# Start-up reordering of the first FFN block (split W0 and x loads, PE warm-up), semaphore reuse, and retuned convolution and pool schedules in the mixer

A Trainium2 kernel in raw Bass, reviewed for correctness before it was run.

## The reference

~~~python
import jax, jax.numpy as jnp
from jax import lax
import numpy as np
D_MODEL = 1024
BATCH = 1
SEQ = 1024
DEPTH = 1
D_FF = 2816
GLA_HEADS = 4
GLA_DK = D_MODEL // 2
GLA_DV = D_MODEL
GLA_HK = GLA_DK // GLA_HEADS
GLA_HV = GLA_DV // GLA_HEADS
GLA_GATE_RANK = 16
GLA_GATE_NORMALIZER = 16.0
GLA_CHUNK = 64
CONV_DIM = D_MODEL
CONV_WIDTH = 31
SPLIT_SIZES = (GLA_DK, GLA_DK, GLA_DV, GLA_GATE_RANK, GLA_DV, 2 * CONV_DIM, 2 * D_MODEL)
SPLIT_POINTS = tuple(int(s) for s in np.cumsum(SPLIT_SIZES)[:-1])
MIX_IN_WIDTH = int(sum(SPLIT_SIZES))
EPS = 1e-6
kernel_name = "hybrid_gla_conformer_conv_macaron"
def rms_norm(x, g):
    x32 = x.astype(jnp.float32)
    y = x32 * lax.rsqrt(jnp.mean(x32 * x32, axis=-1, keepdims=True) + EPS)
    return y.astype(x.dtype) * g
def layer_norm(x, g, b):
    x32 = x.astype(jnp.float32)
    mu = jnp.mean(x32, axis=-1, keepdims=True)
    var = jnp.mean(jnp.square(x32 - mu), axis=-1, keepdims=True)
    return ((x32 - mu) * lax.rsqrt(var + EPS)).astype(x.dtype) * g + b
def swiglu_ffn(h, w_in, w_out):
    gate, up = jnp.split(h @ w_in, 2, axis=-1)
    return (jax.nn.silu(gate) * up) @ w_out
def gla_chunked(q, k, v, log_a):
    B, S, H, HK = q.shape
    HV = v.shape[-1]
    n = S // GLA_CHUNK
    def to_chunks(t):
        return t.reshape(B, n, GLA_CHUNK, H, t.shape[-1]).transpose(1, 0, 3, 2, 4)
    qc, kc, vc = to_chunks(q), to_chunks(k), to_chunks(v)
    bc = jnp.cumsum(to_chunks(log_a), axis=-2)
    causal = jnp.tril(jnp.ones((GLA_CHUNK, GLA_CHUNK), dtype=bool))[:, :, None]
    def step(state, inp):
        q_, k_, v_, b_ = inp
        diff = b_[..., :, None, :] - b_[..., None, :, :]
        decay = jnp.exp(jnp.where(causal, diff, -jnp.inf))
        attn = jnp.einsum('bhik,bhjk,bhijk->bhij', q_, k_, decay)
        o = jnp.einsum('bhij,bhjv->bhiv', attn, v_) + jnp.einsum('bhik,bhkv->bhiv', q_ * jnp.exp(b_), state)
        b_last = b_[..., -1:, :]
        k_dec = k_ * jnp.exp(b_last - b_)
        state = jnp.exp(b_last[..., 0, :])[..., None] * state + jnp.einsum('bhjk,bhjv->bhkv', k_dec, v_)
        return state, o
    state0 = jnp.zeros((B, H, HK, HV), jnp.float32)
    _, o = lax.scan(step, state0, (qc, kc, vc, bc))
    return o.transpose(1, 0, 3, 2, 4).reshape(B, S, H, HV)
def causal_depthwise_conv(u, w, b):
    y = lax.conv_general_dilated(
        u, w[:, None, :].astype(u.dtype), window_strides=(1,), padding=((CONV_WIDTH - 1, 0),),
        dimension_numbers=('NWC', 'WIO', 'NWC'), feature_group_count=u.shape[-1])
    return y + b
def token_mixer(h, w_mix_in, gla_w_gate_up, gla_b_gate, gla_norm_g, gla_w_proj,
                conv_dw_w, conv_dw_b, conv_ln_g, conv_ln_b, conv_w_proj, w_mix_out):
    B, S, _ = h.shape
    z = h @ w_mix_in
    q, k, v, g_lr, og, cu, gates = jnp.split(z, SPLIT_POINTS, axis=-1)
    q = q.reshape(B, S, GLA_HEADS, GLA_HK).astype(jnp.float32) * (GLA_HK ** -0.5)
    k = k.reshape(B, S, GLA_HEADS, GLA_HK).astype(jnp.float32)
    v = v.reshape(B, S, GLA_HEADS, GLA_HV).astype(jnp.float32)
    gate_logit = (g_lr @ gla_w_gate_up + gla_b_gate).astype(jnp.float32)
    log_a = (jax.nn.log_sigmoid(gate_logit) / GLA_GATE_NORMALIZER).reshape(B, S, GLA_HEADS, GLA_HK)
    o = gla_chunked(q, k, v, log_a)
    o = rms_norm(o, gla_norm_g.astype(jnp.float32)).reshape(B, S, GLA_DV).astype(h.dtype)
    y_gla = (o * jax.nn.silu(og)) @ gla_w_proj
    ua, ub = jnp.split(cu, 2, axis=-1)
    u = ua * jax.nn.sigmoid(ub)
    u = causal_depthwise_conv(u, conv_dw_w, conv_dw_b)
    u = jax.nn.silu(layer_norm(u, conv_ln_g, conv_ln_b))
    y_conv = u @ conv_w_proj
    gate_a, gate_b = jnp.split(jax.nn.sigmoid(gates), 2, axis=-1)
    return (gate_a * y_gla + gate_b * y_conv) @ w_mix_out
def setup_inputs(seed: int = 0) -> dict:
    key = jax.random.key(seed)
    ks = jax.random.split(key, 24)
    f32 = jnp.float32
    L = DEPTH
    def nrm(k, shape, scale):
        return jax.random.normal(k, shape, f32) * scale
    def gain(k, shape):
        return 1.0 + 0.05 * jax.random.normal(k, shape, f32)
    return {
        "x": jax.random.normal(ks[0], (BATCH, SEQ, D_MODEL), f32),
        "ffn1_pre_g": gain(ks[1], (L, D_MODEL)),
        "ffn1_w_in": nrm(ks[2], (L, D_MODEL, 2 * D_FF), D_MODEL ** -0.5),
        "ffn1_w_out": nrm(ks[3], (L, D_FF, D_MODEL), D_FF ** -0.5),
        "ffn1_post_g": gain(ks[4], (L, D_MODEL)),
        "mix_pre_g": gain(ks[5], (L, D_MODEL)),
        "w_mix_in": nrm(ks[6], (L, D_MODEL, MIX_IN_WIDTH), D_MODEL ** -0.5),
        "gla_w_gate_up": nrm(ks[7], (L, GLA_GATE_RANK, GLA_DK), GLA_GATE_RANK ** -0.5),
        "gla_b_gate": nrm(ks[8], (L, GLA_DK), 0.1),
        "gla_norm_g": gain(ks[9], (L, GLA_HV)),
        "gla_w_proj": nrm(ks[10], (L, GLA_DV, D_MODEL), GLA_DV ** -0.5),
        "conv_dw_w": nrm(ks[11], (L, CONV_WIDTH, CONV_DIM), CONV_WIDTH ** -0.5),
        "conv_dw_b": nrm(ks[12], (L, CONV_DIM), 0.02),
        "conv_ln_g": gain(ks[13], (L, CONV_DIM)),
        "conv_ln_b": nrm(ks[14], (L, CONV_DIM), 0.02),
        "conv_w_proj": nrm(ks[15], (L, CONV_DIM, D_MODEL), CONV_DIM ** -0.5),
        "w_mix_out": nrm(ks[16], (L, D_MODEL, D_MODEL), D_MODEL ** -0.5),
        "mix_post_g": gain(ks[17], (L, D_MODEL)),
        "ffn2_pre_g": gain(ks[18], (L, D_MODEL)),
        "ffn2_w_in": nrm(ks[19], (L, D_MODEL, 2 * D_FF), D_MODEL ** -0.5),
        "ffn2_w_out": nrm(ks[20], (L, D_FF, D_MODEL), D_FF ** -0.5),
        "ffn2_post_g": gain(ks[21], (L, D_MODEL)),
    }
def reference(x, ffn1_pre_g, ffn1_w_in, ffn1_w_out, ffn1_post_g,
              mix_pre_g, w_mix_in, gla_w_gate_up, gla_b_gate, gla_norm_g, gla_w_proj,
              conv_dw_w, conv_dw_b, conv_ln_g, conv_ln_b, conv_w_proj, w_mix_out, mix_post_g,
              ffn2_pre_g, ffn2_w_in, ffn2_w_out, ffn2_post_g):
    for l in range(DEPTH):
        f = swiglu_ffn(rms_norm(x, ffn1_pre_g[l]), ffn1_w_in[l], ffn1_w_out[l])
        x = x + 0.5 * rms_norm(f, ffn1_post_g[l])
        m = token_mixer(rms_norm(x, mix_pre_g[l]), w_mix_in[l], gla_w_gate_up[l], gla_b_gate[l],
                        gla_norm_g[l], gla_w_proj[l], conv_dw_w[l], conv_dw_b[l], conv_ln_g[l],
                        conv_ln_b[l], conv_w_proj[l], w_mix_out[l])
        x = x + rms_norm(m, mix_post_g[l])
        f = swiglu_ffn(rms_norm(x, ffn2_pre_g[l]), ffn2_w_in[l], ffn2_w_out[l])
        x = x + 0.5 * rms_norm(f, ffn2_post_g[l])
    return x
_drawn_inputs = setup_inputs
def setup_inputs(seed=0):
    import zlib
    import numpy as np
    out = dict(_drawn_inputs(seed))
    spreads = {}
    factors = {'conv_dw_b': 2.878, 'conv_ln_b': 5.617, 'ffn2_post_g': 3.473}
    for name, (base, spread) in spreads.items():
        noise = np.random.default_rng([zlib.crc32(name.encode()), seed]).standard_normal(out[name].shape)
        drawn = base * np.exp(spread * noise) if base else spread * noise
        out[name] = __import__('jax').numpy.asarray(drawn.astype(out[name].dtype))
    for name, factor in factors.items():
        out[name] = (out[name] * factor).astype(out[name].dtype)
    return out
~~~

## The kernel before

This version passed the check below.

Parts that the change does not touch are left out, as marked.

~~~python
import concourse.bass as bass
from concourse import mybir
from contextlib import ExitStack
D, SEQ, DFF = 1024, 1024, 2816
HEADS, DK, DV, RANK = 4, 128, 256, 16
TAPS = 31
EPS = 1e-6
P = 128
KT = D // P
TT = SEQ // P
HALF = SEQ // 2
FB = DFF // P
C_Q, C_K, C_V = 0, HEADS * DK, 2 * HEADS * DK
C_LR = C_V + HEADS * DV
C_OG = C_LR + RANK
C_UA = C_OG + D
C_UB = C_UA + D
C_GA = C_UB + D
C_GB = C_GA + D
V_FFN1, V_MIX, V_FFN2, V_CB, V_LG, V_LB, V_BG, V_GN = 0, 8, 16, 24, 32, 40, 48, 52
VROWS = 54
PAIRS = (("C", 2), ("G", 0), ("C", 3), ("G", 1), ("G", 2), ("C", 4), ("G", 3), ("C", 5), ("G", 4), ("C", 6),
         ("G", 5), ("C", 7), ("G", 6))
NP = len(PAIRS)
MIX_FORM = {"P1": "A11", "P2": "A12", "P6": "S2", "P5": "S1", "P7": "S3", "P4": "A22", "P3": "S4"}
S_HEAD = 0
S_PAIR = 3
S_B = S_PAIR + NP
J_QK, J_V, J_OG = range(3)
S_G7 = S_B + 3 * HEADS
S_GP = S_G7 + 1
S_CP = S_GP + 4
S_END = S_CP + 4
U_X = 0
U_B = 6
U_G7 = U_B + 6 * HEADS
U_GP = U_G7 + 2
U_CP = U_GP + 8
U_END = U_CP + 8
G_N1A = 0
G_N1B = G_N1A + 4
G_HEAD = G_N1B + 4
G_LN = G_HEAD + 16 * HEADS
G_CP = G_LN + 4
H_LG, H_KT, H_LV, H_DIAG, H_ST, H_O, H_OT = -1, 0, 1, 8, 10, 12, 14
# ... lines 46 to 77 left out
LAST = ("P1", "P4", "P6", "P2", "P7", "P3", "P5")
# ... lines 79 to 90 left out
        if t and PAIRS[t - 1][0] == "G":
            here.append((t - 1, "C12"))
        if (j, name) in here:
            return n + here.index((j, name)) + 1
        n += len(here)
LANDED, FIRST_0 = 16, 2
PADS_0, TM_HI_0, U_MUL_0, T_STEP_0, C11_0, C12_0, C22_0 = 2, 2 * KT, 2, 2 * KT - 2, 4, 3, 2
C_PLACE = (0, 1, 0, 1, 1, 2, 2)
CONV_A = ((5, 0, 0), (5, 1, 5), (5, 1, 5), (5, 1, 5), (5, 1, 5), (5, 1, 5), (2, 1, 6), (5, 1, 5), (5, 1, 5), (5, 1, 5),
          (5, 1, 5), (5, 1, 5))
CONV_P = (6, 5, 3, 3)
CONV_B = ((14, 4, 6, 12, 0, 0, 16), (6, 3, 5, 18, 4, 4, 10))
def conv_before(h, n):
    return sum(CONV_P) + sum(sum(CONV_B[x > 0]) for x in range(h)) + sum(CONV_B[h > 0][:n])
def c_landed(c):
# ... lines 106 to 118 left out
PRODUCTS = {"P1": ("A11", "B11", "X"), "P2": ("A12", "B21", "X"), "P3": ("S4", "B22", "W"), "P4": ("A22", "T4", "X"),
            "P5": ("S1", "T1", "Z"), "P6": ("S2", "T2", "Y"), "P7": ("S3", "T3", "Y")}
ORDER = ("P1", "P6", "P5", "P2", "P7", "P3", "P4")
SLOTS = [PRODUCTS[p][0] for p in ORDER]
SUMS = ("S1", "S3", "S2", "S4")
FILLS = ("B11", "B21", "B12", "B22", "T1", "T2", "T3", "T4")
FRONT_P = (["G00", "U00", "G01", "U01", "G10", "U10", "G11", "U11"],
           ["G00", "P1", "U00", "P2", "G01", "U01", "P5", "P6", "P3", "P7", "P4"])
FRONT_W0 = [("A11", "A11"), ("A12", "A12"), ("A21", "S3"), ("A22", "A22")]
FRONT_W = [("A11", 0, "A11", None), ("A12", 0, "A12", None), ("A11", 1, "S2", None), ("A21", 0, "S3", None),
           ("A22", 0, "A22", None), ("A12", 1, "S4", None), ("S1", 1, "S1", None), ("S2", 1, "S2", "P1"),
           ("S4", 1, "S4", "P2"), ("S3", 1, "S3", "U01"), ("A22", 1, "A22", "U01")]
TAKES = ("U2", "U4", "C11", "U3", "C22", "C12", "C21")
FRONT_T = ["C11", "U2", "U4", "C12", "U3", "C22", "C21"]
N_H, N_X = 2 * FB, 32
P_BASE = (0, 7 * FB - 6, 14 * FB - 9)
W_BASE = (0, 7 * FB - 10, 14 * FB - 13)
T_BASE = (0, 7 * FB - 14, 14 * FB - 21)
S_BASE = (0, 4 * FB - 8)
C_BASE = (0, FB - 2)
O_EXTRA = 16
NM = FB // 2
OUT_ORDER = ("P1", "P6", "P5", "P7", "P4", "P3", "P2")
N_L = len(OUT_ORDER) * NM
F_A22, F_A12, F_A11, F_S1, F_S2, F_S3, F_S4 = range(1, 8)
OUT_FORM = {"P1": F_A11, "P6": F_S2, "P5": F_S1, "P7": F_S3, "P4": F_A22, "P3": F_S4, "P2": F_A12}
OUT_RAW = {"P1": (0, 0), "P6": (1, 1), "P5": None, "P7": (1, 1), "P4": (1, 0), "P3": (1, 1), "P2": (1, 0)}
SUMMED = ("P1", "P6", "P7", "P4")
TAIL = {"P2": 4}
DRAINED = {"P1": 0, "P6": 4, "P5": 8, "P7": 12, "P4": 20, "P3": 24, "P2": 28}
N_TSUM, N_OUT, N_DRAIN = len(SUMMED) * NM, 4 * len(OUT_ORDER), 32
RAWS, SETS = 4, 4
N_FREED = sum(NM - TAIL.get(p, 1) for p in OUT_ORDER)
# ... lines 152 to 173 left out
    return 16 * (n * sum(mine) + sum(count(x) for x in range(l % RAWS, l + 1, RAWS)))
def summed(n, l):
    name, m = out_step(l)
    return N_TSUM * n + NM * SUMMED.index(name) + m + 1
def whole_steps(l):
    return sum(1 for x in range(l) if x % NM < NM - TAIL.get(OUT_ORDER[x // NM], 1))
CPLACE = [0, 1, 2, 5, 6, 7, 3, 4]
GP_KS = list(range(KT))
OT_EARLY = KT - 2
CT_KS = [7, 3, 0, 1, 2, 4, 5, 6]
OUT_KS = [0, 5, 1, 2, 3, 4, 6, 7]
POOL_TILES = (1, 3, 5)
def multiplied(q, t):
    tiles = [(a, b) for a in range(3) for b in POOL_TILES if b < 4 or a == 1]
    return tiles.index((q, t)) + 1
XT_FILLS = ("B11", "B21", "B12", "B22", "T2", "T1", "T3", "T4")
XT_SUMS = ("T1", "T2", "T3", "T4")
XT_PIECE = {"B12": 0, "T3": 0, "B21": 1, "T4": 1, "B11": 2, "T1": 2, "B22": 3, "T2": 3}
FRONT_W2 = ("S2", "S1", "A11", "A12", "S3", "S4", "A22")
XT_PARTS = (((0, 1), (1, 2), (2, 4), (4, 6), (6, 8)), ((0, 2), (2, 4), (4, 6), (6, 8)))
def xt_piece(half, k):
    return XT_PIECE[f"B{k // 4 + 1}{half + 1}"]
def xt_part(half, k):
    return next(i for i, (a, b) in enumerate(XT_PARTS[half]) if a <= k < b)
def build(nc, x, ffn1_w_in, ffn1_w_out, ffn1_post_g, w_mix_in, gla_w_gate_up, gla_w_proj, conv_w_proj,
          w_mix_out, mix_post_g, ffn2_pre_g, ffn2_w_in, ffn2_w_out, ffn2_post_g, xt_c_in, cols_c, taps_c,
          ident_c, masks_c, out):
    F32, FR, U8 = mybir.dt.float32, mybir.dt.float32r, mybir.dt.uint8
    ACT, ALU = mybir.ActivationFunctionType, mybir.AluOpType
# ... lines 203 to 211 left out
    def scratch(name, shape):
        return nc.dram_tensor(name, shape, F32, kind="Internal").ap()
# ... lines 214 to 221 left out
    with ctx:
        BASE = -(-nc.sbuf_base // 32) * 32
        def at(name, kb, shape, dt=F32):
            return nc.alloc_sbuf_tensor_at(name, shape, dt, offset=BASE + int(kb * 1024))
        XH = at("XH", 0, [P, KT, SEQ], FR)
        XL = at("XL", 32, [P, KT, SEQ], FR)
# ... lines 228 to 230 left out
        FACC = at("FACC", 112, [P, TT * D])
        HW = [at(f"HW{half}", kb, [P, KT, 2, HALF], FR) for half, kb in enumerate((112, 144))]
        XT = at("XT", 112, [P, 4, 4, HALF])
        XN = at("XN", 32, [P, 2, 4, HALF])
        E = at("E_front", 100, [P, 2, HALF])
# ... lines 236 to 251 left out
        XF = {f: (at(f"{f}h", kb, [P, 4, HALF], FR), at(f"{f}l", kb + 8, [P, 4, HALF], FR))
# ... lines 253 to 273 left out
        R = at("R", 128, [P, 3, SEQ])
        ON = at("ON", 208, [P, TT, DV])
# ... lines 276 to 287 left out
        TF = {f: (at(f"{f}xh", kb, [P, 4, HALF], FR), at(f"{f}xl", kb + 8, [P, 4, HALF], FR))
# ... lines 289 to 295 left out
        CB = at("CB", 144, [P, KT, SEQ])
        OTF = [[at(f"OTF{half}{k}", kb, [P, HALF]) for k, kb in enumerate(kbs)] for half, kbs in enumerate((
# ... lines 298 to 312 left out
        PU = nc.alloc_psum_tensor("PU", [P, 2, 2, 512], F32)
        PG = nc.alloc_psum_tensor("PG", [P, 2, 1024], F32)
        GL, CACC = PG[:, 0, :], PG[:, 1, :]
        BANK = {"X": [PU[:, p, 0, :] for p in range(2)], "Y": [PU[:, p, 1, :] for p in range(2)],
                "Z": [PG[:, p, 0:512] for p in range(2)], "W": [PG[:, p, 512:1024] for p in range(2)]}
        TB = {f: [BANK["Z"][0], BANK["W"][0], BANK["X"][0], BANK["Y"][0]] if f in ("T3", "T4") else
              [BANK["Z"][0], BANK["W"][0], BANK["W"][1], BANK["Y"][1]] for f in FILLS}
        OUTB = [[PG[:, 0, 0:512], PG[:, 0, 512:1024]], [PG[:, 1, 0:512], PG[:, 1, 512:1024]],
                [PU[:, 0, 0, :], PU[:, 0, 1, :]], [PU[:, 1, 0, :], PU[:, 1, 1, :]]]
        XB = [PU[:, 0, 0, :], PU[:, 0, 1, :], PU[:, 1, 1, :], PU[:, 1, 0, :]]
        YB = [PG[:, 0, 0:512], PG[:, 0, 512:1024], PG[:, 1, 0:512], PG[:, 1, 512:1024]]
        MIXB = [OUTB[0], OUTB[1], OUTB[3], OUTB[2]]
# ... lines 325 to 345 left out
        def sem(name):
            return ctx.enter_context(nc.semaphore(name))
# ... lines 348 to 364 left out
        b12_full = [sem(f"b12_full{part}") for part in range(3)]
        t_sum, f_hi, f_lo, step_done, o_done, o_drained = [sem(n) for n in (
            "t_sum", "f_hi", "f_lo", "step_done", "o_done", "o_drained")]
        ident_in, mask_in, const_set, cols_in, taps_in = [sem(n) for n in (
            "ident_in", "mask_in", "const_set", "cols_in", "taps_in")]
        xt_in = [[sem(f"xt_in{half}{i}") for i in range(len(c))] for half, c in enumerate(XT_PARTS)]
        w0_in, w0_ready, xsq, xsq_sum, x_var, x_eps, x_rstd, x_diag, x_rows, row_copied = [sem(n) for n in (
            "w0_in", "w0_ready", "xsq", "xsq_sum", "x_var", "x_eps", "x_rstd", "x_diag", "x_rows", "row_copied")]
        g_scaled, g_half, x_norm, x_t = sem("g_scaled"), sem("g_half"), sem("x_norm"), sem("x_t")
        x_full = [sem(f"x_full{b}") for b in range(3)]
        sq_half, half_eps, pre_half = sem("sq_half"), sem("half_eps"), sem("pre_half")
        gb_full, sq1, rs1, post_a, x_new = [sem(n) for n in ("gb_full", "sq1", "rs1", "post_a", "x_new")]
        pre_mul, gain_in = sem("pre_mul"), sem("gain_in")
# ... lines 378 to 389 left out
        c11_done, c12_done, c22_done = x_t, w0_ready, x_diag
        tm_lo, m_done, m_copy, m_sum, sig_done = [sem(n) for n in ("tm_lo", "m_done", "m_copy", "m_sum", "sig_done")]
        ot_full = [sem("ot_full0"), sem("ot_full1")]
        ot_lo, ct_lo, c_early, c_late, c_sum = [sem(n) for n in ("ot_lo", "ct_lo", "c_early", "c_late", "c_sum")]
        m_ready, centred, sq_ready, sq_sum, rs_ready, diag_ready, scaled, c_act, mm_t = [sem(n) for n in (
            "m_ready", "centred", "sq_ready", "sq_sum", "rs_ready", "diag_ready", "scaled", "c_act", "mm_t")]
        second_full = [sem("second_full0"), sem("second_full1")]
        gt_full = [sem("gt_full0"), sem("gt_full1")]
        mt_full = [sem("mt_full0"), sem("mt_full1")]
        m_stored = [sem("m_stored0"), sem("m_stored1")]
        y_done, y_drained = sem("y_done"), sem("y_drained")
        out_stored = sem("out_stored")
        block = ctx.enter_context(nc.Block())
        @block.sync
        def _(sp):
# ... lines 405 to 432 left out
            def pre_gain(g):
                sp.dma_start(gP[:, :], g[0, :].partition_broadcast(P)).then_inc(gain_in, 16)
            def load_xt(half, part):
                a, b = XT_PARTS[half][part]
                sp.dma_start(XT[:, xt_piece(half, a), a % 4:a % 4 + b - a, :],
                             xt_c_in[half, a:b, :, :].rearrange("k p t -> p k t")).then_inc(xt_in[half][part], 16)
            def gate_raw(par, wv, j):
                sp.dma_start(pw[:, par, 0, :, :], wv[:, :, ds(j * P, P)]).then_inc(gate_full[par], 16)
            def up_raw(par, wv, j):
                sp.dma_start(pw[:, par, 1, :, :], wv[:, :, ds(DFF + j * P, P)]).then_inc(up_full[par], 16)
            def pair_raw(n, j, par, wv):
                if n == 0 and isinstance(j, int) and j == 2:
                    sp.wait_ge(gate_full[0], 16)
                    sp.wait_ge(up_full[0], 16)
                else:
                    sp.wait_ge(form_lo, forms_done(n, j - 2, "A22"))
                gate_raw(par, wv, j)
                up_raw(par, wv, j)
            def store_even(n, m, src):
                sp.wait_ge(hid_ready, N_H * n + 4 * m + 2)
                sp.dma_start(f_d[ds(m, 1), :, F_A11, :].rearrange("a p t -> p (a t)"), src).then_inc(e_stored, 16)
            def store_odd_front():
                sp.wait_ge(hid_ready, 4)
                for form, src in ((F_A22, sb1[:, 1, :]), (F_A12, u3[:, 1, :])):
                    sp.dma_start(f_d[ds(0, 1), :, form, :].rearrange("a p t -> p (a t)"), src).then_inc(o_stored, 16)
            def store_odd(n, m):
                sp.wait_ge(hid_ready, N_H * n + 4 * m + 4)
# ... lines 460 to 491 left out
            def weight_rows(ov):
                return ov.rearrange("p (m a) c -> p m a c", a=2)
            def b12_load(n, part, ov):
                sp.wait_ge(p_done, products_done(n, FB - 1, "P5"))
                ms = slice(4 * part, min(4 * part + 4, NM))
                sp.dma_start(B12[:, ms, :], weight_rows(ov)[:, ms, 0, HALF:]).then_inc(b12_full[part], 16)
            def step_load(n, l, ov):
                name, m = out_step(l)
                r, form = l % RAWS, OUT_FORM[name]
                if l < RAWS:
                    sp.wait_ge(p_done, products_done(n, FB - 1, "P1"))
                else:
                    sp.wait_ge(f_lo, N_L * n + l - RAWS + 1)
                    if l < RAWS + NM:
                        sp.wait_ge(t_sum, summed(n, l - RAWS))
                stored = {F_A11: e_stored, F_A12: o_stored, F_A22: o_stored}.get(form, s_stored)
                sp.wait_ge(stored, 16 * (NM * n + m + 1) + (O_EXTRA if stored is o_stored else 0))
                sp.dma_start(f_raw[:, r, 0, :], f_d[m, :, form, :]).then_inc(f_full[r], 16)
                if OUT_RAW[name] is not None:
# ... lines 511 to 527 left out
                        store_x(q, dst, done, l // 2 - 33)
                        residual(q, src, l // 2 - 30)
                for t in range(4, TT):
                    store_x(q, dst, done, t)
                    if t + 3 < TT:
                        residual(q, src, t + 3)
            sp.dma_start(cols[:, 0:VROWS], cols_c).then_inc(cols_in, 16)
            sp.dma_start(W0[:, 0, 0:4, :], w1v[:, 0:4, 0:P]).then_inc(w0_in, 16)
            load_xt(0, 0)
            load_xt(0, 1)
            sp.dma_start(W0[:, 0, 4:8, :], w1v[:, 4:8, 0:P]).then_inc(gate_full[0], 16)
            load_xt(0, 2)
            load_xt(0, 3)
            sp.dma_start(W0[:, 1, :, :], w1v[:, :, ds(DFF, P)]).then_inc(up_full[0], 16)
            load_xt(0, 4)
            sp.dma_start(ident[:, :], ident_c).then_inc(ident_in, 16)
            for part in range(len(XT_PARTS[1])):
                load_xt(1, part)
            gate_raw(1, w1v, 1)
            up_raw(1, w1v, 1)
            pair_raw(0, 2, 0, w1v)
            sp.dma_start(cw[:, :], taps_c).then_inc(taps_in, 16)
# ... lines 550 to 572 left out
            def store_u(c, q):
                sp.wait_ge(u_mul, U_MUL_0 + c + 1)
                sp.dma_start(u_d[c, :, :], tmx[q][:, 0, :, :].rearrange("p a t -> p (a t)")).then_inc(tmp_stored[q], 16)
            def store_gate(j, f):
# ... lines 577 to 580 left out
            def load_u(c):
                q, landed = (0, LANDED + 16 * (c + 1)) if c < 2 else pair_stored(pair_of_tile(c))
                sp.wait_ge(tmp_stored[q], landed)
                if c < 2:
                    sp.wait_ge(pads_set, PADS_0 + 2)
                else:
                    sp.wait_ge(conv_step, conv_at(c - 2, TAPS - 1, 1 if c > 5 else 0) + 1)
# ... lines 588 to 720 left out
        def _(pe):
# ... lines 722 to 855 left out
            def product(n, name, j, par, slot=None, fills=None):
# ... lines 857 to 874 left out
                for k in range(4):
# ... lines 876 to 879 left out
                    last = pe.matmul(dst, ws[:, slot, 1, k, :], hi[:, k, :], start=False, stop=(k == 3))
                last.then_inc(p_done, 1)
            def whole(n, half, up):
                if half:
                    if up:
# ... lines 885 to 888 left out
                for part in range(2):
# ... lines 890 to 893 left out
                    for k in range(4):
# ... lines 895 to 897 left out
                        last = pe.matmul(dst, ws[:, slot, 1, k, :], hi[:, k, :], start=False, stop=(part + k == 4))
                last.then_inc(p_done, 1)
            def x_transposes(n, form):
                tile0 = {"B11": 0, "B21": 0, "B12": 4, "B22": 4, "T1": 0, "T2": 4, "T3": 4, "T4": 0}[form]
# ... lines 902 to 914 left out
                    elif form != "B11":
                        pe.wait_ge(x_lo, r - 3)
                    for j in range(4):
                        c = (tile0 + j) * D + (f0 + k) * P
                        last = pe.transpose(TB[form][k][:, j * P:(j + 1) * P], FACC[:, c:c + P], ident[:, :])
                    last.then_inc(tr_done, 1)
            def raw_block(up, half, bank, spread=None):
                dst = BANK[bank][0]
                for k in range(KT):
                    if spread is not None and k == (6 if spread else 4):
                        x_spread(spread)
                    if up == 0:
                        pe.wait_ge(w0_ready, 1 + k // 4)
                        pe.wait_ge(xt_in[half][xt_part(half, k)], 16)
                    elif k == 0:
                        pe.wait_ge(w0_ready, 3)
                    last = pe.matmul(dst, W0[:, up, k, :], XT[:, xt_piece(half, k), k % 4, :],
                                     start=(k == 0), stop=(k == KT - 1))
                last.then_inc(p_done, 1)
            def x_mean(half):
                pe.wait_ge(xsq_sum, 7 * half + 7)
                for c in range(4):
                    last = pe.matmul(BANK["YW"[half]][1][:, c:c + 1], s_x[:, half, c * P:(c + 1) * P], ones_m[:, 0:1],
                                     start=True, stop=True)
                last.then_inc(x_var, 1)
            def x_spread(half):
                pe.wait_ge(x_diag, half + 1)
                pe.matmul(BANK["YW"[half]][1], ones_m[:, :], diag_x[:, half, :], start=True, stop=True).then_inc(x_rows, 1)
            def pair_block(up, half, bank):
                if up:
                    pe.wait_ge(hid_ready, half + 1)
                dst = BANK[bank][1]
                for part in range(2):
# ... lines 948 to 952 left out
                    for k in range(4):
                        pe.wait_ge(x_lo, fills_of(0, xform) + k + 1)
                        pe.matmul(dst, ws[:, w, 0, k, :], hi[:, k, :], start=(part + k == 0), stop=False)
                        pe.matmul(dst, ws[:, w, 0, k, :], lo[:, k, :], start=False, stop=False)
                        last = pe.matmul(dst, ws[:, w, 1, k, :], hi[:, k, :], start=False, stop=(part + k == 4))
                last.then_inc(p_done, 1)
            def first_phase():
                pe.wait_ge(const_set, 3)
                raw_block(0, 0, "X")
                x_mean(0)
                raw_block(1, 0, "Y", 0)
                x_mean(1)
                raw_block(0, 1, "Z", 1)
                raw_block(1, 1, "W")
                pair_block(0, 0, "X")
                pair_block(1, 0, "Y")
                pair_block(0, 1, "Z")
                pair_block(1, 1, "W")
                for name in ORDER:
                    product(0, name, 2, 0, None, fills_of(0, PRODUCTS[name][1]))
# ... lines 973 to 1006 left out
            def out_phase(n):
                def block(dst, s, t, first, final):
                    tok = slice(t * P, (t + 1) * P)
                    pe.matmul(dst, f_h[s][:, 0, tok], f_h[s][:, 1, :], start=first, stop=False)
# ... lines 1011 to 1229 left out
        def _(act):
            A = act.activation
# ... lines 1232 to 1285 left out
            def fill(banks, done, n, gain, half, fps=range(4)):
                for fp in fps:
                    act.wait_ge(done, n + fp + 1)
                    for fi in range(2):
                        f = 2 * fp + fi
                        A(XH[:, f, half * HALF:(half + 1) * HALF], banks(fp % 2, fi), ACT.Copy,
                          scale=cols[:, gain + f:gain + f + 1]).then_inc(xt_hi, 1)
            def u_fill(u, gain, half, fps=range(4)):
                fill(lambda p, b: PU[:, p, b, :], unit_done, u, gain, half, fps)
            def g_fill(g, gain, half):
                fill(lambda p, b: PG[:, p, b * 512:(b + 1) * 512], g_done, g, gain, half)
            def form(n, name, j, par, slot=None, freed=None):
# ... lines 1298 to 1301 left out
                elif name in ("A21", "A22"):
                    act.wait_ge(up_full[par], 16 * (pairs + 1))
                else:
                    act.wait_ge(form_sum, S_BASE[n] + 4 * (jj - 2 + n) + SUMS.index(name) + 1)
                if freed is not None:
                    act.wait_ge(p_done, freed)
                A(ws[:, SLOTS.index(slot or name), 0, :, :], form_source(name, par), ACT.Copy).then_inc(form_hi, 1)
            def front_forms(n, first, last):
                for name, j, slot, freed in FRONT_W[first:last]:
                    form(n, name, j, j, slot, freed and products_done(n, 1, freed))
            def x_fill(n, form, ks=range(4)):
                if form == "T4":
                    act.wait_ge(p_done, products_done(n, 0, "U01"))
                for k in ks:
                    act.wait_ge(tr_done, 4 * FILLS.index(form) + k + 1)
                    A(XF[form][0][:, k, :], TB[form][k], ACT.Copy).then_inc(x_hi, 1)
            def copy_p1(n, j, par):
                act.wait_ge(p_done, products_done(n, j, "P1"))
                if not isinstance(j, int) or j >= 2:
                    act.wait_ge(hid_ready, N_H * n + 2 * (j - 1))
                A(sb1[:, par, :], BANK["X"][par], ACT.Copy).then_inc(p1_taken, 1)
            def gate0(n, j, par):
                act.wait_ge(taken, taken_by(n, j, "C11"))
# ... lines 1325 to 1329 left out
            def whole_gate(n, half):
                act.wait_ge(p_done, products_done(n, 0, f"G0{half}"))
                A((sb1, u3)[half][:, 0, :], BANK["X"][0], ACT.Silu).then_inc((gated0, gated1)[half], 1)
            def hidden_pair(n, j, par, ahead, extra=None, copy=True):
                def following(name):
                    if ahead:
# ... lines 1336 to 1350 left out
            def x_square(half, k):
                act.wait_ge(xt_in[half][xt_part(half, k)], 16)
                i = KT * half + k
                if i >= 4:
                    act.wait_ge(xsq_sum, 7 * ((i - 4) // KT) + max((i - 4) % KT, 1))
                A(sq_x[:, i % 4, :], XT[:, xt_piece(half, k), k % 4, :], ACT.Square).then_inc(xsq, 1)
            def xt_fill(form):
                src = norm_place(form)
                if form == "T4":
                    act.wait_ge(p_done, products_done(0, 1, "U11"))
                for k in range(4):
                    if form[0] == "B":
# ... lines 1363 to 1366 left out
            def copy_row(half):
                act.wait_ge(x_rows, half + 1)
                A(x_row[:, half, :], BANK["YW"[half]][1], ACT.Copy).then_inc(row_copied, 1)
            def raw_gate(half):
                act.wait_ge(g_scaled, half + 1)
                buf = (sb1, u3)[half][:, 0, :]
                A(buf, buf, ACT.Silu).then_inc((gated0, gated1)[half], 1)
            def pair_gate(half):
                act.wait_ge(p_done, products_done(0, 1, f"G1{half}"))
                A((sb1, u3)[half][:, 1, :], BANK["XZ"[half]][1], ACT.Silu).then_inc((gated0, gated1)[half], 1)
            def form0(i):
                name, slot = FRONT_W0[i]
                form(0, name, 1, 1, slot)
            def first_front():
                act.wait_ge(cols_in, 16)
                for half in range(2):
                    for k in range(KT):
                        x_square(half, k)
                copy_row(0)
                for i in range(4):
                    form0(i)
# ... lines 1388 to 1437 left out
            def step_hi(n, l):
# ... lines 1439 to 1443 left out
                if l < 2:
                    act.wait_ge(p_done, products_done(n, FB - 1, "P6"))
                elif l < SETS:
                    act.wait_ge(p_done, P_BASE[n + 1])
                    if l == 3:
                        act.wait_ge(hid_ready, N_H * (n + 1))
# ... lines 1450 to 1790 left out
        def _(dve):
            TT_, STT, TS = dve.tensor_tensor, dve.scalar_tensor_tensor, dve.tensor_scalar
# ... lines 1793 to 1979 left out
            def step_sum(n, l):
# ... lines 1981 to 1985 left out
                if name == "P1":
                    dve.wait_ge(b12_full[m // 4], 16 * (n + 1))
                    dve.wait_ge(p_done, P_BASE[n + 1])
                    op = TT_(T1[:, m, :], B12[:, m, :], b, ALU.subtract)
                elif name == "P6":
# ... lines 1991 to 2011 left out
            def drain(n, name, t):
# ... lines 2013 to 2025 left out
                elif name == "P7":
                    dve.wait_ge(o_drained, base + DRAINED["P5"] + t + 1)
                    TT_(c22, bank, c12, ALU.add).then_inc(o_drained, 1)
                    op = TT_(c21, bank, c21, ALU.add)
                elif name == "P4":
# ... lines 2031 to 2057 left out
                                drain(n, name, t)
                    if l in (61, 63, 65, 67):
                        post((l - 61) // 2, q)
                    if 71 <= l < 75:
                        gain_half(l - 67, q, 1)
            def w0_scale(i):
                up, k = ((0, slice(0, 4)), (0, slice(4, 8)), (1, slice(0, 8)))[i]
                w = W0[:, up, k, :]
                g = cols[:, V_FFN1 + k.start:V_FFN1 + k.stop].rearrange("p (k a) -> p k a", a=1)
                TT_(w, w, g.to_broadcast([P, k.stop - k.start, P]), ALU.mult).then_inc(w0_ready, 1)
            def xsq_add(half, k):
                dve.wait_ge(xsq, KT * half + k + 1)
                if k > 1:
                    dve.wait_ge(xsq_sum, 7 * half + k - 1)
                first = sq_x[:, (KT * half) % 4, :] if k == 1 else s_x[:, half, :]
                TT_(s_x[:, half, :], first, sq_x[:, (KT * half + k) % 4, :], ALU.add).then_inc(xsq_sum, 1)
            def x_eps_add(half):
                dve.wait_ge(x_var, half + 1)
                TS(st[:, 8 * half:8 * half + 4], BANK["YW"[half]][1][:, 0:4], EPS, None, ALU.add).then_inc(x_eps, 1)
            def x_diagonal(half):
                dve.wait_ge(x_rstd, half + 1)
# ... lines 2079 to 2082 left out
            def g_scale(half):
                dve.wait_ge(row_copied, half + 1)
                dve.wait_ge(p_done, products_done(0, 0, f"G0{half}"))
                TT_((sb1, u3)[half][:, 0, :], BANK["XZ"[half]][0], x_row[:, half, :], ALU.mult).then_inc(g_scaled, 1)
            def xt_norm(form):
                half, k0 = int(form[2]) - 1, 4 * (int(form[1]) - 1)
                if form == "B11":
                    dve.wait_ge(row_copied, 1)
                elif form == "B21":
                    dve.wait_ge(p_done, products_done(0, 0, "U00"))
                for k in range(4):
                    x = XT[:, XT_PIECE[form], k, :]
# ... lines 2095 to 2101 left out
            def xt_sum(form):
# ... lines 2103 to 2107 left out
                elif form == "T2":
                    dve.wait_ge(p_done, products_done(0, 0, "U01"))
                    dve.wait_ge(x_t, 1)
                elif form == "T4":
# ... lines 2112 to 2117 left out
            def raw_hidden(half):
                dve.wait_ge((gated0, gated1)[half], 1)
                buf = (sb1, u3)[half][:, 0, :]
                TT_(buf, BANK["YW"[half]][1], buf, ALU.mult).then_inc(g_half, 1)
                dve.wait_ge(g_half, half + 1)
                dve.wait_ge(p_done, products_done(0, 0, f"U0{half}"))
                TT_(E[:, half, :], BANK["YW"[half]][0], buf, ALU.mult).then_inc(hid_ready, 1)
            def pair_hidden(half):
                done_product(0, 1, f"U1{half}")
                dve.wait_ge((gated0, gated1)[half], 2)
                buf = (sb1, u3)[half][:, 1, :]
                TT_(buf, BANK["YW"[half]][1], buf, ALU.mult).then_inc(hid_ready, 1)
            def first_front():
                dve.wait_ge(cols_in, 16)
                dve.wait_ge(w0_in, 16)
                w0_scale(0)
                dve.wait_ge(gate_full[0], 16)
                w0_scale(1)
                for k in range(1, 6):
                    xsq_add(0, k)
                dve.wait_ge(up_full[0], 16)
                w0_scale(2)
                xsq_add(0, 6), xsq_add(0, 7)
                x_eps_add(0)
                for k in range(1, 4):
                    xsq_add(1, k)
                dve.wait_ge(ident_in, 16)
                x_diagonal(0)
                for k in range(4, 8):
# ... lines 2147 to 2227 left out
            def t_lo(n, name):
                hi, lo = TF[name]
                dve.wait_ge(tm_hi, TM_HI_0 + n)
                TT_(lo[:, :, :], tf[name == "T3"][:, :, :], hi[:, :, :], ALU.subtract).then_inc(tm_lo, 1)
            def mix_add(j, name):
# ... lines 2233 to 2244 left out
            TT_(t1[:, :, :], quadrant(XH, "B22"), quadrant(XH, "B12"), ALU.subtract).then_inc(t_step, 1)
            dve.wait_ge(t_step, T_STEP_0 + 1)
            TT_(t0[:, :, :], t0[:, :, :], quadrant(XL, "B12"), ALU.add).then_inc(t_step, 1)
            rank_lo(1)
            dve.wait_ge(t_step, T_STEP_0 + 2)
            TT_(t1[:, :, :], t1[:, :, :], quadrant(XL, "B22"), ALU.add).then_inc(t_step, 1)
            dve.wait_ge(t_step, T_STEP_0 + 3)
            TT_(t0[:, :, :], t0[:, :, :], quadrant(XL, "B11"), ALU.subtract).then_inc(t_step, 1)
            dve.wait_ge(t_step, T_STEP_0 + 4)
            TT_(t1[:, :, :], t1[:, :, :], quadrant(XL, "B12"), ALU.subtract).then_inc(t_step, 1)
            t_lo(1, "T1")
            TT_(t0[:, :, :], quadrant(XH, "B22"), t0[:, :, :], ALU.subtract).then_inc(t_step, 1)
            t_lo(2, "T3")
            dve.wait_ge(t_step, T_STEP_0 + 7)
            TT_(t0[:, :, :], t0[:, :, :], quadrant(XL, "B22"), ALU.add).then_inc(t_step, 1)
            t_lo(3, "T2")
            mix_add(0, "C11")
            TT_(t0[:, :, :], quadrant(XH, "B21"), t0[:, :, :], ALU.subtract).then_inc(t_step, 1)
            dve.wait_ge(t_step, T_STEP_0 + 9)
            TT_(t0[:, :, :], t0[:, :, :], quadrant(XL, "B21"), ALU.add).then_inc(t_step, 1)
            def wide_taps(first, last):
                for i in range(first, last):
                    c, w = 2 * (i // 62) + i % 2, i % 62 // 2
                    acc, src, tap = PG[:, c % 2, :], ub[:, c % 2, w:w + SEQ], cw[:, 8 * w + c:8 * w + c + 1]
                    if w == 0:
                        dve.wait_ge(u_in[c % 2], LANDED + 16 * (c // 2 + 1))
                    if i > 1:
                        dve.wait_ge(conv_step, i - 1)
                    if w == 0:
                        TS(acc, src, tap, cols[:, V_CB + c:V_CB + c + 1], ALU.mult, ALU.add).then_inc(conv_step, 1)
                        continue
                    if w == TAPS - 1 and c > 1:
                        dve.wait_ge(c_stored[C_PLACE[c]], c_landed(c) - 16)
                    STT(c_out[C_PLACE[c]][:, :] if w == TAPS - 1 else acc, src, tap, acc, ALU.mult, ALU.add)\
                        .then_inc(conv_step, 1)
            def taps(first, last):
                for i in range(first, last):
                    c, w, half = 4 + i // 62, i % 62 // 2, i % 2
# ... lines 2283 to 2286 left out
                    if w == 0:
                        dve.wait_ge(u_in[c % 2], LANDED + 16 * (c // 2 + 1))
                        TS(CACC[:, tok], src, tap, cols[:, V_CB + c:V_CB + c + 1], ALU.mult, ALU.add).then_inc(conv_step, 1)
                        continue
                    dst = CACC
# ... lines 2292 to 2298 left out
                    STT(dst[:, tok], src, tap, CACC[:, tok], ALU.mult, ALU.add).then_inc(conv_step, 1)
            t_lo(4, "T4")
            dve.wait_ge(tm_lo, 4)
            for a in range(2):
                dve.memset(ub[:, a, 0:TAPS - 1], 0.0).then_inc(pads_set, 1)
            mix_add(0, "C22")
            wide_taps(0, 5)
            n = 5
            for j in range(1, NP - 1):
                a, b, c = CONV_A[j]
                if j > 1:
                    mix_add(j - 1, "C22")
                wide_taps(n, n + a)
                mix_add(j, "C11")
# ... lines 2313 to 2424 left out
            def head(h):
# ... lines 2426 to 2428 left out
                p, n_free = gla_free(h, H_LG)
                TS(R[:, 1, :], GL, cols[:, V_BG + h:V_BG + h + 1], 0.0, ALU.add, ALU.min).then_inc(g_free[p], 1)
                head_taps(h, 1)
                dve.wait_ge(g_free[p], n_free)
# ... lines 2433 to 2489 left out
            chain(HEADS - 1, 4, 7)
            for d in range(2):
                out_gate(HEADS - 1, d, og)
            taps(conv_before(HEADS, 0), 248)
            def gated(e, half):
                if e == 1:
                    dve.wait_ge(second_full[half], 16)
                else:
                    dve.wait_ge(gt_full[half], 16 * max(e, 1))
                if e == 0:
                    m = mt[:, half, :, :]
                    dve.wait_ge(unit_free[half], U_GP // 2 + 1)
                    TT_(m, m, gt[:, half, :, :], ALU.mult).then_inc(m_ready, 1)
# ... lines 2503 to 2592 left out
        def _(pool):
            PT, PS = pool.tensor_tensor, pool.tensor_scalar
# ... lines 2595 to 2735 left out
            def u_gate(q):
                x = tmx[q]
                PT(x[:, 0, :, :], x[:, 0, :, :], x[:, 1, :, :], ALU.mult).then_inc(u_mul, 1)
            def mix_sum(j, name):
                s = S_PAIR + j
                if name == "S1":
# ... lines 2742 to 2762 left out
            def u_pair(j):
                pool.wait_ge(sig_done, sigs(j, "C21"))
                pool.wait_ge(c11_done, C11_0 + j + 1)
                pool.wait_ge(c12_done, C12_0 + j + 1)
                u_gate((j + 1) % 2)
            for name in SUMS:
# ... lines 2769 to 2783 left out
            def period(j):
# ... lines 2785 to 2800 left out
                    mix_sum(1, "S2")
                if behind:
                    u_pair(j - 1)
                if j == NP - 1:
                    pool.wait_ge(m_done, made(j, "P5"))
                    lo(S_B)
                if ahead:
                    mix_sum(j + 1, "S4")
                    mix_rest(j + 1, "S2")
                    mix_rest(j + 1, "S1")
                    mix_rest(j + 1, "S3")
            for j in range(NP + 1):
                period(j)
            def out_scales(h, half):
                pool.wait_ge(o_sq, 8 * h + 4 * half + 4)
                rstd(st[:, 4 * half:4 * half + 4], st[:, 20 + 4 * half:24 + 4 * half], 4, 1.0 / DV,
                     16 + 2 * h + half + 1, o_rs)
# ... lines 2818 to 2880 left out
INPUTS = ["x", "ffn1_w_in", "ffn1_w_out", "ffn1_post_g", "w_mix_in", "gla_w_gate_up", "gla_w_proj", "conv_w_proj",
          "w_mix_out", "mix_post_g", "ffn2_pre_g", "ffn2_w_in", "ffn2_w_out", "ffn2_post_g"]
COLUMNS = ((V_FFN1, "ffn1_pre_g"), (V_MIX, "mix_pre_g"), (V_FFN2, "ffn2_pre_g"), (V_CB, "conv_dw_b"),
           (V_LG, "conv_ln_g"), (V_LB, "conv_ln_b"), (V_BG, "gla_b_gate"), (V_GN, "gla_norm_g"))
def kernel(**inputs):
# ... lines 2886 to 2901 left out
    args = [nc.dram_tensor(n, a.shape, mybir.dt.from_np(a.dtype), kind="ExternalInput").ap() for n, a in arrays.items()]
    out = nc.dram_tensor("out_dram", (1, SEQ, D), mybir.dt.float32, kind="ExternalOutput").ap()
# ... lines 2904 to 2907 left out
~~~

## The change

The change shortens the start of the kernel. The first up weights are loaded and scaled in two halves, the first x pieces arrive in smaller DMAs shared between the SP and ACT queues, and the PE runs nine warm-up matmuls and then interleaves gate and up blocks as their operands land. The mean and spread matmuls move to points where their inputs should already be ready. In the mixer, the convolution taps are redistributed between the pair additions, and one pool sum of pair 1 moves behind two residuals. `second_full` now reuses two start-up semaphores, with its wait raised to match.

~~~diff
--- before.py
+++ after.py
@@ -93,11 +93,11 @@
         if (j, name) in here:
             return n + here.index((j, name)) + 1
         n += len(here)
 LANDED, FIRST_0 = 16, 2
-PADS_0, TM_HI_0, U_MUL_0, T_STEP_0, C11_0, C12_0, C22_0 = 2, 2 * KT, 2, 2 * KT - 2, 4, 3, 2
+PADS_0, TM_HI_0, U_MUL_0, T_STEP_0, C11_0, C12_0, C22_0 = 2, 2 * KT, 2, 2 * KT - 2, 4, 4, 2
 C_PLACE = (0, 1, 0, 1, 1, 2, 2)
-CONV_A = ((5, 0, 0), (5, 1, 5), (5, 1, 5), (5, 1, 5), (5, 1, 5), (5, 1, 5), (2, 1, 6), (5, 1, 5), (5, 1, 5), (5, 1, 5),
+CONV_A = ((0, 0, 0), (2, 2, 6), (5, 1, 6), (5, 1, 6), (5, 1, 6), (5, 1, 6), (4, 0, 6), (5, 1, 5), (5, 1, 6), (5, 1, 5),
           (5, 1, 5), (5, 1, 5))
 CONV_P = (6, 5, 3, 3)
 CONV_B = ((14, 4, 6, 12, 0, 0, 16), (6, 3, 5, 18, 4, 4, 10))
 def conv_before(h, n):
@@ -176,8 +176,9 @@
     name, m = out_step(l)
     return N_TSUM * n + NM * SUMMED.index(name) + m + 1
 def whole_steps(l):
     return sum(1 for x in range(l) if x % NM < NM - TAIL.get(OUT_ORDER[x // NM], 1))
+WARM = 9
 CPLACE = [0, 1, 2, 5, 6, 7, 3, 4]
 GP_KS = list(range(KT))
 OT_EARLY = KT - 2
 CT_KS = [7, 3, 0, 1, 2, 4, 5, 6]
@@ -189,9 +190,9 @@
 XT_FILLS = ("B11", "B21", "B12", "B22", "T2", "T1", "T3", "T4")
 XT_SUMS = ("T1", "T2", "T3", "T4")
 XT_PIECE = {"B12": 0, "T3": 0, "B21": 1, "T4": 1, "B11": 2, "T1": 2, "B22": 3, "T2": 3}
 FRONT_W2 = ("S2", "S1", "A11", "A12", "S3", "S4", "A22")
-XT_PARTS = (((0, 1), (1, 2), (2, 4), (4, 6), (6, 8)), ((0, 2), (2, 4), (4, 6), (6, 8)))
+XT_PARTS = (((0, 1), (1, 2), (2, 3), (3, 4), (4, 6), (6, 8)), ((0, 2), (2, 4), (4, 6), (6, 8)))
 def xt_piece(half, k):
     return XT_PIECE[f"B{k // 4 + 1}{half + 1}"]
 def xt_part(half, k):
     return next(i for i, (a, b) in enumerate(XT_PARTS[half]) if a <= k < b)
@@ -367,8 +368,9 @@
             "t_sum", "f_hi", "f_lo", "step_done", "o_done", "o_drained")]
         ident_in, mask_in, const_set, cols_in, taps_in = [sem(n) for n in (
             "ident_in", "mask_in", "const_set", "cols_in", "taps_in")]
         xt_in = [[sem(f"xt_in{half}{i}") for i in range(len(c))] for half, c in enumerate(XT_PARTS)]
+        w0_up_in = sem("w0_up_in")
         w0_in, w0_ready, xsq, xsq_sum, x_var, x_eps, x_rstd, x_diag, x_rows, row_copied = [sem(n) for n in (
             "w0_in", "w0_ready", "xsq", "xsq_sum", "x_var", "x_eps", "x_rstd", "x_diag", "x_rows", "row_copied")]
         g_scaled, g_half, x_norm, x_t = sem("g_scaled"), sem("g_half"), sem("x_norm"), sem("x_t")
         x_full = [sem(f"x_full{b}") for b in range(3)]
@@ -392,9 +394,9 @@
         ot_full = [sem("ot_full0"), sem("ot_full1")]
         ot_lo, ct_lo, c_early, c_late, c_sum = [sem(n) for n in ("ot_lo", "ct_lo", "c_early", "c_late", "c_sum")]
         m_ready, centred, sq_ready, sq_sum, rs_ready, diag_ready, scaled, c_act, mm_t = [sem(n) for n in (
             "m_ready", "centred", "sq_ready", "sq_sum", "rs_ready", "diag_ready", "scaled", "c_act", "mm_t")]
-        second_full = [sem("second_full0"), sem("second_full1")]
+        second_full = [w0_up_in, xt_in[0][5]]
         gt_full = [sem("gt_full0"), sem("gt_full1")]
         mt_full = [sem("mt_full0"), sem("mt_full1")]
         m_stored = [sem("m_stored0"), sem("m_stored1")]
         y_done, y_drained = sem("y_done"), sem("y_drained")
@@ -530,17 +532,16 @@
                 for t in range(4, TT):
                     store_x(q, dst, done, t)
                     if t + 3 < TT:
                         residual(q, src, t + 3)
-            sp.dma_start(cols[:, 0:VROWS], cols_c).then_inc(cols_in, 16)
             sp.dma_start(W0[:, 0, 0:4, :], w1v[:, 0:4, 0:P]).then_inc(w0_in, 16)
-            load_xt(0, 0)
-            load_xt(0, 1)
+            for part in range(1, 4):
+                load_xt(0, part)
+            sp.dma_start(W0[:, 1, 0:4, :], w1v[:, 0:4, ds(DFF, P)]).then_inc(w0_up_in, 16)
             sp.dma_start(W0[:, 0, 4:8, :], w1v[:, 4:8, 0:P]).then_inc(gate_full[0], 16)
-            load_xt(0, 2)
-            load_xt(0, 3)
-            sp.dma_start(W0[:, 1, :, :], w1v[:, :, ds(DFF, P)]).then_inc(up_full[0], 16)
             load_xt(0, 4)
+            load_xt(0, 5)
+            sp.dma_start(W0[:, 1, 4:8, :], w1v[:, 4:8, ds(DFF, P)]).then_inc(up_full[0], 16)
             sp.dma_start(ident[:, :], ident_c).then_inc(ident_in, 16)
             for part in range(len(XT_PARTS[1])):
                 load_xt(1, part)
             gate_raw(1, w1v, 1)
@@ -917,21 +918,19 @@
                     for j in range(4):
                         c = (tile0 + j) * D + (f0 + k) * P
                         last = pe.transpose(TB[form][k][:, j * P:(j + 1) * P], FACC[:, c:c + P], ident[:, :])
                     last.then_inc(tr_done, 1)
-            def raw_block(up, half, bank, spread=None):
+            def raw_block(up, half, bank, first=0, end=KT):
                 dst = BANK[bank][0]
-                for k in range(KT):
-                    if spread is not None and k == (6 if spread else 4):
-                        x_spread(spread)
+                for k in range(first, end):
+                    if half == 0 and k % 4 == 0:
+                        pe.wait_ge(w0_ready, 1 + up + 2 * (k // 4))
                     if up == 0:
-                        pe.wait_ge(w0_ready, 1 + k // 4)
                         pe.wait_ge(xt_in[half][xt_part(half, k)], 16)
-                    elif k == 0:
-                        pe.wait_ge(w0_ready, 3)
                     last = pe.matmul(dst, W0[:, up, k, :], XT[:, xt_piece(half, k), k % 4, :],
                                      start=(k == 0), stop=(k == KT - 1))
-                last.then_inc(p_done, 1)
+                if end == KT:
+                    last.then_inc(p_done, 1)
             def x_mean(half):
                 pe.wait_ge(xsq_sum, 7 * half + 7)
                 for c in range(4):
                     last = pe.matmul(BANK["YW"[half]][1][:, c:c + 1], s_x[:, half, c * P:(c + 1) * P], ones_m[:, 0:1],
@@ -957,14 +956,23 @@
                         last = pe.matmul(dst, ws[:, w, 1, k, :], hi[:, k, :], start=False, stop=(part + k == 4))
                 last.then_inc(p_done, 1)
             def first_phase():
                 pe.wait_ge(const_set, 3)
-                raw_block(0, 0, "X")
+                for _ in range(WARM):
+                    pe.matmul(BANK["X"][0][:, 0:P], ones_m[:, :], ones_m[:, :], start=True, stop=True)
+                raw_block(0, 0, "X", 0, 4)
+                raw_block(1, 0, "Y", 0, 4)
+                raw_block(0, 0, "X", 4)
                 x_mean(0)
-                raw_block(1, 0, "Y", 0)
+                raw_block(1, 0, "Y", 4)
+                raw_block(0, 1, "Z", 0, 1)
+                x_spread(0)
+                raw_block(0, 1, "Z", 1, 5)
                 x_mean(1)
-                raw_block(0, 1, "Z", 1)
-                raw_block(1, 1, "W")
+                raw_block(0, 1, "Z", 5)
+                raw_block(1, 1, "W", 0, 2)
+                x_spread(1)
+                raw_block(1, 1, "W", 2)
                 pair_block(0, 0, "X")
                 pair_block(1, 0, "Y")
                 pair_block(0, 1, "Z")
                 pair_block(1, 1, "W")
@@ -1377,8 +1385,12 @@
             def form0(i):
                 name, slot = FRONT_W0[i]
                 form(0, name, 1, 1, slot)
             def first_front():
+                act.dma_start(cols[:, 0:VROWS], cols_c).then_inc(cols_in, 16)
+                a, b = XT_PARTS[0][0]
+                act.dma_start(XT[:, xt_piece(0, a), a % 4:a % 4 + b - a, :],
+                              xt_c_in[0, a:b, :, :].rearrange("k p t -> p k t")).then_inc(xt_in[0][0], 16)
                 act.wait_ge(cols_in, 16)
                 for half in range(2):
                     for k in range(KT):
                         x_square(half, k)
@@ -2060,9 +2072,9 @@
                         post((l - 61) // 2, q)
                     if 71 <= l < 75:
                         gain_half(l - 67, q, 1)
             def w0_scale(i):
-                up, k = ((0, slice(0, 4)), (0, slice(4, 8)), (1, slice(0, 8)))[i]
+                up, k = i % 2, slice(4 * (i // 2), 4 * (i // 2) + 4)
                 w = W0[:, up, k, :]
                 g = cols[:, V_FFN1 + k.start:V_FFN1 + k.stop].rearrange("p (k a) -> p k a", a=1)
                 TT_(w, w, g.to_broadcast([P, k.stop - k.start, P]), ALU.mult).then_inc(w0_ready, 1)
             def xsq_add(half, k):
@@ -2130,15 +2142,19 @@
             def first_front():
                 dve.wait_ge(cols_in, 16)
                 dve.wait_ge(w0_in, 16)
                 w0_scale(0)
+                xsq_add(0, 1)
+                dve.wait_ge(w0_up_in, 16)
+                w0_scale(1)
+                xsq_add(0, 2), xsq_add(0, 3)
                 dve.wait_ge(gate_full[0], 16)
-                w0_scale(1)
-                for k in range(1, 6):
+                w0_scale(2)
+                for k in range(4, 7):
                     xsq_add(0, k)
                 dve.wait_ge(up_full[0], 16)
-                w0_scale(2)
-                xsq_add(0, 6), xsq_add(0, 7)
+                w0_scale(3)
+                xsq_add(0, 7)
                 x_eps_add(0)
                 for k in range(1, 4):
                     xsq_add(1, k)
                 dve.wait_ge(ident_in, 16)
@@ -2301,10 +2317,9 @@
             dve.wait_ge(tm_lo, 4)
             for a in range(2):
                 dve.memset(ub[:, a, 0:TAPS - 1], 0.0).then_inc(pads_set, 1)
             mix_add(0, "C22")
-            wide_taps(0, 5)
-            n = 5
+            n = 0
             for j in range(1, NP - 1):
                 a, b, c = CONV_A[j]
                 if j > 1:
                     mix_add(j - 1, "C22")
@@ -2492,9 +2507,9 @@
                 out_gate(HEADS - 1, d, og)
             taps(conv_before(HEADS, 0), 248)
             def gated(e, half):
                 if e == 1:
-                    dve.wait_ge(second_full[half], 16)
+                    dve.wait_ge(second_full[half], LANDED + 16)
                 else:
                     dve.wait_ge(gt_full[half], 16 * max(e, 1))
                 if e == 0:
                     m = mt[:, half, :, :]
@@ -2803,12 +2818,16 @@
                     u_pair(j - 1)
                 if j == NP - 1:
                     pool.wait_ge(m_done, made(j, "P5"))
                     lo(S_B)
+                if ahead and j:
+                    mix_sum(j + 1, "S4")
                 if ahead:
-                    mix_sum(j + 1, "S4")
                     mix_rest(j + 1, "S2")
                     mix_rest(j + 1, "S1")
+                if j == 0:
+                    mix_sum(1, "S4")
+                if ahead:
                     mix_rest(j + 1, "S3")
             for j in range(NP + 1):
                 period(j)
             def out_scales(h, half):
~~~

## The check

The check is the build for the chip, then a run in the instruction-level simulator with its race detector on. The run must end, and the outputs must be finite and agree with the reference within bounds. The ways it can end:

A. it passes
B. a data race: two accesses to the same memory (SBUF, PSUM or DRAM) that nothing orders, a PSUM bank conflict among them
C. a semaphore race: a wait that different increments can meet, or an increment or clear that is not ordered with a wait and can change what the wait sees
D. deadlock or hang: instructions wait on each other for ever, whether the build finds the cycle, the simulator stops, or the run times out
E. NaN or inf turns up in an output or on the way
F. wrong values: finite, but they differ from the reference by more than the check allows
G. a read of memory that was never written or still holds another tile's data, or an access out of bounds
H. the build refuses the kernel: no space, an operand or instruction that the hardware rules do not allow, or a check of the builder such as low-precision accumulation
I. the chip stops the program with an error

## The review, before the run

**W0 scaling.** `w0_scale(i)` now covers gate 0:4, up 0:4, gate 4:8 and up 4:8 for i = 0..3. The DVE waits on `w0_in`, `w0_up_in`, `gate_full[0]` and `up_full[0]` in that same order. PE waits `1 + up + 2 * (k // 4)`, which gives 1, 2, 3 and 4 for X low, Y low, X high and Y high. These match. The half-1 blocks have no wait, but PE has already passed `w0_ready >= 4` in program order. `w0_ready` is also `c12_done`, and `C12_0` moves from 3 to 4 with it.

**x pieces.** The new parts map k = 0,1,2,3 to parts 0..3, k = 4,5 to part 4 and k = 6,7 to part 5. SP issues parts 1..5 and ACT issues part 0, so each semaphore gets 16 once at start-up. ACT issues `cols` and part 0 before it waits for either.

**Squares.** `xsq_add(0, k)` still runs k = 1..7 in order. ACT's square 4 needs only `xsq_sum >= 1`, which `xsq_add(0, 1)` now supplies early. `x_mean(0)` needs 7, and `w0_scale(3)` comes before `x_eps_add(0)`, so no cycle forms.

**PE groups.** X[0], Y[0], Z[0] and W[0] are separate 2 KiB banks. The mean and spread write Y[1] and W[1], so open groups do not clear each other's bits (the Trainium skill, "PSUM — Partial Sum Buffer"). Only the segment with `end == KT` increments `p_done`, and the order stays G00, U00, G01, U01. Warm-up writes X[0] on the same engine, and k = 0 of the real group has `start=True`. `ones_m` is already used as a [P, P] operand, behind `const_set >= 3`.

**In-place normalisation.** `xt_norm("B11")` waits only for `row_copied`, which follows `x_spread(0)`. The old spread sat after Y's k = 3. The new one follows all of Y, so the ordering is stronger. Between the old and new positions of the half-1 mean and spread, PE waits only on loads and on `x_diag >= 1`. That value arrives before DVE needs the half-1 mean.

**second_full.** Its two semaphores each hold 16 from start-up, and `gated` waits `LANDED + 16`. The later DMAs should be ordered behind the start-up waits by the whole kernel in between. The start-up waits are for 16 only. Another alias that reaches `xt_in[0][5]` would break this; none is visible. The former indices 0..4 keep their 16.

**Convolution.** The old total is 5 + 55 + 9 + 55 = 124. The new one is 10 + 48 + 10 + 11 + 12 + 33 = 124, which is 4 × 31. At every visible checkpoint the new count is at or below the old. Before `mix_add(6, "C11")` both reach 62, so `load_u(2)` and `load_u(3)` are released at the same place. Entry 11 starts at 113 in both, so the last wide taps keep their place. Tap waits use i, not the table.

**Pool order.** For pair 1 the order becomes rest S2, rest S1, sum S4, rest S3. S4 stays the last sum and the residuals keep their order, so separate counters are unaffected. A cycle would need ACT to take the high part of S4 before S2 or S1. `MIX_FORM` lists S4 last, which argues against that. A shared counter, or a residual written over the S2 sum, would break it. The bodies of `mix_sum` and `mix_rest` are not shown, so this place deserves the least trust.

**Numerics.** Each accumulation keeps its k order, and the sums and taps are the same.

A 70%, B 7%, C 7%, D 8%, E 1%, F 3%, G 1%, H 2%, I 1%.

Forecast: A.

## The result

The version passed the check. It also gave the right result on a Trainium2 chip.

## Which parts matter

Each of these was run through the same check:

- the change without its part at lines 961 to 1381 (from `raw_block(0, 0, "X")`) of the kernel before: deadlocked ("DeadlockException: Deadlock detected! / simulate(): machine quiescent with 7 timeline(s) still parked — deadlock: /   core 0 I-12577: parked on SemWait { wait: SyncWait { sync_type: semaphore, id: 154, ant_name: Some("cols_in"), wait_mode: sem_ge_imm, wait_value: Some(16), wait_reg: None }, receive_overhead_ns: 11 }")
- the change without its part at lines 2305 to 2811 (from `wide_taps(0, 5)`) of the kernel before: failed with a data race ("RaceCondition: Single-core race (core 0) / WRITE(PG) without proper synchronization with prior op WRITE(PG) which is DVE instruction #760, but this WRITE is only synchronized with DVE instructions through #759. / Prior Instruction I-13954 : DVE TensorScalarPtr wait:S[conv_step]>=126 out=[dt.float32@PG_set+1024:[[2048, 128], [1, 1024]]] in=[dt.float32@ub_144_set+1055:[[2108, 128], [1, 1024]], dt.float32@cw_192_set+13:[[248, 128], [1, 1]], dt.float32@PG_set+1024:[[2048, 128], [1, 1024]]] op0=AluOpType.mult reverse0=False op1=AluOpType.add reverse1=False ap")

## Why

Two of the change's parts are decided by runs. The rest stands on printed lines and on the pass of the whole.

**The load of `cols`.** SP's `sp.dma_start(cols[:, 0:VROWS], cols_c)` is removed, and ACT's `act.dma_start(cols[:, 0:VROWS], cols_c).then_inc(cols_in, 16)` takes its place, ahead of ACT's own wait. ACT and DVE both wait in `first_front` for `cols_in` to reach 16. With the part at lines 961 to 1381 left out, neither load exists. The run stopped with a wait on `cols_in` parked. This is a missing producer, not a circle. The printed line does not name the engine. That part also held the new PE order, and the run says nothing separate about it.

**The tap count.** Entries 1 to 11 of the new `CONV_A` add up to 10 + 48 + 10 + 11 + 12 + 33 = 124, which is 4 tiles of 31 taps, so the count must start at `n = 0`. The run that kept `wide_taps(0, 5)` and `n = 5` with the new table would go up to 129. Its race message fits. The prior write waits for 126, which is `i - 1` for i = 127. The formulas give c = 5 and w = 1, and 8 · 1 + 5 is the printed `cw` offset 13. The write goes to `PG[:, 1, :]`, which is also `CACC`, where `taps` starts its own tiles. The later write's own text is not printed.

**Weights and `w0_ready`.** DVE scales gate low, up low, gate high and up high. PE waits `1 + up + 2 * (k // 4)`, which gives 1, 2, 3 and 4 for those four. Up blocks need no wait on x, because the gate segment with the same k precedes them on PE. `w0_ready` is also `c12_done`, so the fourth increment needs `C12_0` at 4. Left at 3, Pool's wait in `u_pair` would pass one increment early (not run).

**Open accumulation groups.** X[0] stays open while Y[0] starts. They are different 2 KiB banks of `PU`, and the mean and spread go to Y[1] and W[1]. A starting matmul clears written-bits only in its own bank, as the Trainium skill page "PSUM — Partial Sum Buffer" states. In one shared bank, the second start would have overwritten the first group's partial sum (not run). The warm-up results in X[0] are replaced by the k = 0 matmul with `start=True`.

**Product counts.** `if end == KT:` leaves one `p_done` increment per block, in the order G00, U00, G01, U01. With an increment per segment, the wait for U01 in `raw_hidden(1)` would already be met before the second segment of W runs (not run); `g_scale` also waits for `row_copied`, which follows the gate block of its half.

**Statistics.** DVE code places `x_eps_add(0)` and `x_diagonal(0)` before the half-1 adds 4 to 7. PE places `x_spread(0)` before `x_mean(1)`. Each side therefore gives the other what it needs next. `x_spread(0)` now also follows every PE read of half 0 of `XT`, so `row_copied` promises more than before.

**`second_full`.** `w0_up_in` and `xt_in[0][5]` hold 16 from the start, and `gated` waits `LANDED + 16` = 32. A wait of 16 would be met by the start-up load (not run alone).

**Not settled.** The `n = 5` run also kept the old Pool order and the old `second_full` wait, but it ended with this race, whose printed text names neither. No run tests those two, `C12_0`, the banks or the warm-up separately. Why Pool may take `S4` of pair 1 later depends on lines that are left out.

## On a chip

In general a simulator pass leaves open how engines and DMA queues overlap in real time; the page "PSUM — Partial Sum Buffer" says the chip does not stall colliding bank accesses but raises an error, often with wrong data. For this version the chip result was also right. Whether the nine warm-up matmuls and the split loads save time is shown by nothing here.

## The review in hindsight

The forecast of A was right. The steps that carry it are counts closed by code: the four `w0_ready` values, the single `p_done` increment per block, and "The new one is 10 + 48 + 10 + 11 + 12 + 33 = 124, which is 4 × 31." The run that kept the old start at 5 shows that this last sum had to be checked together with `n = 0`. The note that ACT issues `cols` before waiting for it names the pairing whose absence deadlocked the other run.

One step is softer than the rest. For `second_full` the review says the later DMAs "should be ordered behind the start-up waits by the whole kernel in between", which quotes no line for the order. The numbers 16 and 32 were right, and the pass agrees. The Pool order was named as the place of least trust, which was fair. The pass shows it holds, but no run isolates it.

## What to carry to other kernels

When a schedule table is rebalanced, add up its entries together with the starting index and compare with the number of work items: here the new table with the old start ran past 124 taps and raced. When a load moves to another queue, check that its semaphore still has a producer, that the increments add up to what each wait expects, and that an engine that both issues the load and waits for it issues it first. When accumulation groups are interleaved, check that the open groups lie in different PSUM banks, since a starting matmul clears the written-bits of the whole bank in the quadrants it writes.
